# A change to a kernel

A Trainium2 kernel in Tile. Each change is traced through the code before it is run; then its result is given, and at the end why.

## The inputs

From the reference program:

~~~python
D_MODEL = 1024
BATCH = 1
SEQ = 512
DEPTH = 1
CONV_A_WIDTH = 512
CONV_A_K = 3
DN_HEADS = 8
DN_DK = 128
DN_DV = 128
DN_CONV_K = 5
CHUNK = 64
DN_QK = DN_HEADS * DN_DK
DN_VW = DN_HEADS * DN_DV
N_BRANCH = 2
D_FF = 2816
N_MOD = 9
EPS = 1e-6
SPLIT_SIZES = (
    CONV_A_WIDTH,
    CONV_A_WIDTH,
    CONV_A_WIDTH,
    2 * DN_QK + DN_VW,
    DN_VW,
    4 * DN_HEADS,
    N_BRANCH * D_MODEL,
)
IN_COLS = sum(SPLIT_SIZES)
SPLIT_OFFSETS = tuple(int(v) for v in np.cumsum(SPLIT_SIZES)[:-1])
kernel_name = "bidir_hybrid_conv_gdn_macaron_adaln"
_drawn_inputs = setup_inputs
def setup_inputs(seed: int = 0) -> dict:
    key = jax.random.key(seed)
    ks = jax.random.split(key, 24)
    L = DEPTH
    f32 = jnp.float32
    def nrm(k, shape, fan_in):
        return jax.random.normal(k, shape, f32) * (fan_in ** -0.5)
    def gain(k, shape):
        return 1.0 + 0.02 * jax.random.normal(k, shape, f32)
    def a_log(k):
        return jnp.log(jax.random.uniform(k, (L, DN_HEADS), f32, minval=1.0, maxval=16.0))
    def dt_bias(k):
        dt = jnp.exp(jax.random.uniform(k, (L, DN_HEADS), f32,
                                        minval=math.log(1e-3), maxval=math.log(1e-1)))
        return dt + jnp.log(-jnp.expm1(-dt))
    return {
        "x": jax.random.normal(ks[0], (BATCH, SEQ, D_MODEL), f32),
        "c": jax.random.normal(ks[1], (BATCH, D_MODEL), f32),
        "w_ada": nrm(ks[2], (L, D_MODEL, N_MOD * D_MODEL), D_MODEL),
        "b_ada": 0.02 * jax.random.normal(ks[3], (L, N_MOD * D_MODEL), f32),
        "norm_ffn1": gain(ks[4], (L, D_MODEL)),
        "w_ffn1_up": nrm(ks[5], (L, D_MODEL, 2 * D_FF), D_MODEL),
        "w_ffn1_down": nrm(ks[6], (L, D_FF, D_MODEL), D_FF),
        "norm_mix": gain(ks[7], (L, D_MODEL)),
        "w_in": nrm(ks[8], (L, D_MODEL, IN_COLS), D_MODEL),
        "conv_a": nrm(ks[9], (L, CONV_A_K, CONV_A_WIDTH), CONV_A_K),
        "conv_dn": nrm(ks[10], (L, DN_CONV_K, 2 * DN_QK + DN_VW), DN_CONV_K),
        "a_log_fwd": a_log(ks[11]),
        "dt_bias_fwd": dt_bias(ks[12]),
        "a_log_bwd": a_log(ks[13]),
        "dt_bias_bwd": dt_bias(ks[14]),
        "dn_norm": gain(ks[15], (L, DN_DV)),
        "w_a_out": nrm(ks[16], (L, CONV_A_WIDTH, D_MODEL), CONV_A_WIDTH),
        "w_b_out": nrm(ks[17], (L, DN_VW, D_MODEL), DN_VW),
        "w_out": nrm(ks[18], (L, D_MODEL, D_MODEL), D_MODEL),
        "norm_ffn2": gain(ks[19], (L, D_MODEL)),
        "w_ffn2_up": nrm(ks[20], (L, D_MODEL, 2 * D_FF), D_MODEL),
        "w_ffn2_down": nrm(ks[21], (L, D_FF, D_MODEL), D_FF),
        "norm_final": gain(ks[22], (D_MODEL,)),
    }
def setup_inputs(seed=0):
    import zlib
    import numpy as np
    out = dict(_drawn_inputs(seed))
    spreads = {}
    factors = {'norm_ffn1': 5.49,
     'norm_mix': 2.816,
     'a_log_bwd': 2.843,
     'dn_norm': 45.808,
     'norm_ffn2': 22.89,
     'norm_final': 7.839}
    for name, (base, spread) in spreads.items():
        noise = np.random.default_rng([zlib.crc32(name.encode()), seed]).standard_normal(out[name].shape)
        drawn = base * np.exp(spread * noise) if base else spread * noise
        out[name] = __import__('jax').numpy.asarray(drawn.astype(out[name].dtype))
    for name, factor in factors.items():
        out[name] = (out[name] * factor).astype(out[name].dtype)
    return out
~~~

## The kernel

This version passes the check below.

~~~python
from contextlib import ExitStack
import concourse.bass as bass
import concourse.tile as tile
from concourse import mybir
from concourse._compat import with_exitstack
F32 = mybir.dt.float32
F32R = mybir.dt.float32r
I32 = mybir.dt.int32
ACT = mybir.ActivationFunctionType
ALU = mybir.AluOpType
AX = mybir.AxisListType
PSUM = bass.MemoryType.PSUM
DRAM = bass.MemoryType.DRAM
P = 128
T = 512
D = 1024
KT = D // P
FF = 2816
FT = FF // P
NC = T // P
H = 8
EPS = 1e-6
WOFF = 1000
@with_exitstack
def tile_layer(
    ctx: ExitStack,
    tc: tile.TileContext,
    xT,
    cT,
    w_ada,
    b_ada,
    norms,
    dnn,
    w1u,
    w1d,
    w_in,
    w_ba,
    cva,
    cvd,
    hp,
    w_ao,
    w_bo,
    w_o,
    w2u,
    w2d,
    out,
):
    nc = tc.nc
    pe, act, dve, pool = nc.tensor, nc.scalar, nc.vector, nc.gpsimd
    def open_pool(stack, name, bufs=1, **kw):
        return stack.enter_context(tc.tile_pool(name=name, bufs=bufs, **kw))
    const = open_pool(ctx, "const")
    wraw = open_pool(ctx, "wraw", bufs=4)
    wsp = open_pool(ctx, "wsp", bufs=2)
    upool = open_pool(ctx, "upool")
    big = open_pool(ctx, "big")
    sm = {}
    psum = open_pool(ctx, "psum", bufs=3, space=PSUM)
    psx = open_pool(ctx, "psx", bufs=1, space=PSUM)
    psum_ch = open_pool(ctx, "psum_ch", bufs=3, space=PSUM)
    def bank(tag="acc", pool_=None):
        return (pool_ or psum).tile([P, 512], F32, tag=tag, name=tag)
    ones = const.tile([P, P], F32, name="ones")
    pool.memset(ones[:], 1.0)
    ident = const.tile([P, P], F32, name="ident")
    pool.affine_select(out=ident[:], in_=ones[:], pattern=[[-1, P]], compare_op=ALU.is_equal,
                       fill=0.0, base=0, channel_multiplier=1)
    tri = const.tile([P, 2, P], F32, name="tri")
    pool.affine_select(out=tri[:, 0, :], in_=ones[:], pattern=[[1, P]], compare_op=ALU.is_ge,
                       fill=0.0, base=0, channel_multiplier=-1)
    pool.affine_select(out=tri[:, 1, :], in_=ones[:], pattern=[[-1, P]], compare_op=ALU.is_ge,
                       fill=0.0, base=0, channel_multiplier=1)
    mhalf = const.tile([P, 32], F32, name="mhalf")
    pool.memset(mhalf[:], -0.5)
    c_sb = const.tile([P, KT], F32, name="c_sb")
    nc.sync.dma_start(c_sb[:], cT)
    b_sb = const.tile([P, 72], F32, name="b_sb")
    nc.scalar.dma_start(b_sb[:], b_ada)
    nw = const.tile([P, 4, KT], F32, name="nw")
    nc.scalar.dma_start(nw[:], norms)
    dn_w = const.tile([P, 1], F32, name="dn_w")
    nc.scalar.dma_start(dn_w[:], dnn)
    cva_sb = const.tile([P, 4, 3], F32, name="cva_sb")
    nc.scalar.dma_start(cva_sb[:], cva)
    cvd_sb = const.tile([P, 24, 5], F32, name="cvd_sb")
    nc.scalar.dma_start(cvd_sb[:], cvd)
    hp_sb = const.tile([P, 2, 16], F32, name="hp_sb")
    nc.scalar.dma_start(hp_sb[:], hp.unsqueeze(0).to_broadcast([P, 2, 16]))
    h = big.tile([P, KT, T], F32, tag="big", name="h")
    nc.sync.dma_start(h[:, 0:4, :], xT[:, 0:4, :])
    nc.scalar.dma_start(h[:, 4:8, :], xT[:, 4:8, :])
    cs = const.tile([P, KT], F32, name="cs")
    act.activation(out=cs[:], in_=c_sb[:], func=ACT.Silu)
    mod = const.tile([P, 72], F32, name="mod")
    ga = const.tile([P, 3, KT], F32, name="ga")
    def ada_block(n):
        acc = sm["p"].tile([P, 512], F32, tag="t", name="ada")
        for q in range(4):
            raw = wraw.tile([P, 2, 512], F32, tag="raw", name="raw")
            nc.sync.dma_start(raw[:], w_ada[n, q])
            for i in range(2):
                k = 2 * q + i
                if k == 0:
                    dve.tensor_scalar(out=acc[:], in0=raw[:, i, :], scalar1=cs[:, 0:1], scalar2=None,
                                      op0=ALU.mult)
                else:
                    dve.scalar_tensor_tensor(out=acc[:], in0=raw[:, i, :], scalar=cs[:, k : k + 1],
                                             in1=acc[:], op0=ALU.mult, op1=ALU.add)
        ps = bank("tp", psx)
        for i in range(4):
            pe.matmul(ps[:, i : i + 1], acc[:, i * P : (i + 1) * P], ones[:, 0:1], start=True, stop=True)
        dve.tensor_tensor(out=mod[:, 4 * n : 4 * n + 4], in0=ps[:, 0:4], in1=b_sb[:, 4 * n : 4 * n + 4],
                          op=ALU.add)
    def mod_scale(i):
        dve.scalar_tensor_tensor(out=ga[:, i, :], in0=mod[:, 24 * i + 8 : 24 * i + 16], scalar=1.0,
                                 in1=nw[:, i, :], op0=ALU.add, op1=ALU.mult)
    def mod_gate(i):
        dve.tensor_scalar(out=mod[:, 24 * i + 16 : 24 * i + 24], in0=mod[:, 24 * i + 16 : 24 * i + 24],
                          scalar1=0.5, scalar2=None, op0=ALU.mult)
    def weight(src, nk, eng=None):
        with tc.high_priority(WOFF):
            raw = wraw.tile([P, nk, P], F32, tag="raw", name="raw")
            (eng or nc.sync).dma_start(raw[:], src)
            hi = wsp.tile([P, nk, P], F32R, tag="hi", name="hi")
            act.copy(hi[:], raw[:])
            lo = wsp.tile([P, nk, P], F32R, tag="lo", name="lo")
            dve.tensor_sub(lo[:], raw[:], hi[:].bitcast(F32))
        return hi, lo
    def product(ps, w, rhs, k0, nk, first, last):
        (wh, wl), (rh, rl) = w, rhs
        for k in range(nk):
            a, b = first and k == 0, last and k == nk - 1
            pe.matmul(ps[:], wh[:, k, :], rl[:, k0 + k, :], start=a, stop=False)
            pe.matmul(ps[:], wh[:, k, :], rh[:, k0 + k, :], start=False, stop=False)
            pe.matmul(ps[:], wl[:, k, :], rh[:, k0 + k, :], start=False, stop=b)
    def split(hi, lo, src):
        act.copy(hi, src)
        dve.tensor_sub(lo, src, hi.bitcast(F32))
    def square_in(ssum, hk, k):
        if k == 0:
            act.activation(out=ssum[:], in_=hk, func=ACT.Square)
        else:
            sq = sm["p"].tile([P, T], F32, tag="sq", name="sq")
            act.activation(out=sq[:], in_=hk, func=ACT.Square)
            dve.tensor_add(ssum[:], ssum[:], sq[:])
    def rstd_bcast(ssum):
        ps = bank("tp", psx)
        for i in range(NC):
            pe.matmul(ps[:, i : i + 1], ssum[:, i * P : (i + 1) * P], ones[:, 0:1], start=True, stop=True)
        ms = sm["p"].tile([P, NC], F32, tag="ms", name="ms")
        dve.tensor_scalar(out=ms[:], in0=ps[:, 0:NC], scalar1=1.0 / D, scalar2=EPS, op0=ALU.mult,
                          op1=ALU.add)
        rs = sm["p"].tile([P, NC], F32, tag="rs", name="rs")
        pool.tensor_tensor(out=rs[:], in0=ms[:], in1=mhalf[:, 0:NC], op=ALU.pow)
        diag = sm["p"].tile([P, NC, P], F32, tag="sq", name="diag")
        for i in range(NC):
            dve.tensor_scalar(out=diag[:, i, :], in0=ident[:], scalar1=rs[:, i : i + 1], scalar2=None,
                              op0=ALU.mult)
        bc = bank("tp", psx)
        pe.matmul(bc[:], ones[:], diag[:].rearrange("p a b -> p (a b)"), start=True, stop=True)
        return bc
    def modulated(h, ssum, i):
        uh = upool.tile([P, KT, T], F32R, tag="uh", name="uh")
        ul = upool.tile([P, KT, T], F32R, tag="ul", name="ul")
        bc = rstd_bcast(ssum)
        for k in range(KT):
            t = sm["p"].tile([P, T], F32, tag="t", name="t")
            sh = mod[:, 24 * i + k : 24 * i + k + 1]
            dve.scalar_tensor_tensor(out=t[:], in0=h[:, k, :], scalar=ga[:, i, k : k + 1], in1=bc[:],
                                     op0=ALU.mult, op1=ALU.mult)
            act.activation(out=uh[:, k, :], in_=t[:], func=ACT.Identity, bias=sh)
            dve.scalar_tensor_tensor(out=ul[:, k, :], in0=t[:], scalar=sh, in1=uh[:, k, :].bitcast(F32),
                                     op0=ALU.add, op1=ALU.subtract)
        return uh, ul
    def ffn(st, u, h, wu, wd, gate0, ssum, hook=None):
        gp = open_pool(st, "gp")
        tp = open_pool(st, "ftp", bufs=2)
        gh = gp.tile([P, FT, T], F32R, name="gh")
        gl = gp.tile([P, FT, T], F32R, name="gl")
        for j in range(FT):
            ps = []
            for s in range(2):
                w = weight(wu[2 * j + s], KT)
                ps.append(bank())
                product(ps[-1], w, u, 0, KT, True, True)
            if hook:
                hook(j)
            sa = tp.tile([P, T], F32, tag="sa", name="sa")
            act.activation(out=sa[:], in_=ps[0][:], func=ACT.Silu)
            dve.tensor_mul(sa[:], sa[:], ps[1][:])
            split(gh[:, j, :], gl[:, j, :], sa[:])
        for m in range(KT):
            ps = bank()
            for k0, nk in ((0, 8), (8, 8), (16, 6)):
                w = weight(wd[m, :, k0 : k0 + nk, :], nk)
                product(ps, w, (gh, gl), k0, nk, k0 == 0, k0 == 16)
            dve.scalar_tensor_tensor(out=h[:, m, :], in0=ps[:], scalar=mod[:, gate0 + m : gate0 + m + 1],
                                     in1=h[:, m, :], op0=ALU.mult, op1=ALU.add)
            square_in(ssum, h[:, m, :], m)
    def mixer(st, u, h, ssum):
        uh, ul = u
        dnc = open_pool(st, "dnc")
        scr = open_pool(st, "scr", bufs=2, space=DRAM)
        hsave = scr.tile([P, KT, T], F32, tag="hsave", name="hsave")
        nc.scalar.dma_start(hsave[:], h[:])
        yb = big.tile([P, H, T], F32, tag="big", name="yb")
        yad = scr.tile([P, 4, T], F32, tag="yad", name="yad")
        def project(i):
            ps = bank()
            product(ps, weight(w_in[i], KT), u, 0, KT, True, True)
            return ps
        with ExitStack() as dd:
            beta = dnc.tile([P, NC, 16], F32, name="beta")
            G = dnc.tile([P, 2, NC, H], F32, name="G")
            eG = dnc.tile([P, 2, NC, H], F32, name="eG")
            dt = open_pool(dd, "dt")
            raw = dt.tile([P, KT, 32], F32, tag="bar", name="bar")
            nc.sync.dma_start(raw[:], w_ba)
            bhi = dt.tile([P, KT, 32], F32R, tag="bah", name="bah")
            blo = dt.tile([P, KT, 32], F32R, tag="bal", name="bal")
            split(bhi[:], blo[:], raw[:])
            ps = bank()
            for k in range(KT):
                pe.matmul(ps[0:32, :], bhi[:, k, :], ul[:, k, :], start=k == 0, stop=False)
                pe.matmul(ps[0:32, :], bhi[:, k, :], uh[:, k, :], start=False, stop=False)
                pe.matmul(ps[0:32, :], blo[:, k, :], uh[:, k, :], start=False, stop=k == KT - 1)
            bat = dt.tile([32, T], F32, tag="bat", name="bat")
            act.copy(bat[:], ps[0:32, :])
            ps = bank("tp", psx)
            for c in range(NC):
                pe.transpose(ps[:, 32 * c : 32 * c + 32], bat[:, P * c : P * c + P], ident[0:32, 0:32])
            tb = ps[:, 0 : 32 * NC].rearrange("p (c x) -> p c x", c=NC)
            act.activation(out=beta[:], in_=tb[:, :, 0:16], func=ACT.Sigmoid)
            x = dt.tile([P, NC, 16], F32, tag="spx", name="spx")
            dve.tensor_tensor(out=x[:], in0=tb[:, :, 16:32],
                              in1=hp_sb[:, 1, :].unsqueeze(1).to_broadcast([P, NC, 16]), op=ALU.add)
            nea = dt.tile([P, 16], F32, tag="nea", name="nea")
            act.activation(out=nea[:], in_=hp_sb[:, 0, :], func=ACT.Exp)
            e = dt.tile([P, NC, 16], F32, tag="spe", name="spe")
            act.activation(out=e[:], in_=x[:], func=ACT.Abs)
            act.activation(out=e[:], in_=e[:], func=ACT.Exp, scale=-1.0)
            s = dt.tile([P, NC, 16], F32, tag="sps", name="sps")
            dve.tensor_scalar(out=s[:], in0=e[:], scalar1=2.0, scalar2=None, op0=ALU.add)
            dve.reciprocal(s[:], s[:])
            dve.tensor_mul(s[:], s[:], e[:])
            s2 = dt.tile([P, NC, 16], F32, tag="sp2", name="sp2")
            dve.tensor_mul(s2[:], s[:], s[:])
            dve.tensor_scalar(out=e[:], in0=s2[:], scalar1=1.0 / 17, scalar2=None, op0=ALU.mult)
            for n in (15, 13, 11, 9, 7, 5, 3):
                dve.scalar_tensor_tensor(out=e[:], in0=e[:], scalar=1.0 / n, in1=s2[:], op0=ALU.add,
                                         op1=ALU.mult)
            dve.scalar_tensor_tensor(out=e[:], in0=e[:], scalar=1.0, in1=s[:], op0=ALU.add, op1=ALU.mult)
            dve.tensor_scalar(out=x[:], in0=x[:], scalar1=0.0, scalar2=None, op0=ALU.max)
            dve.scalar_tensor_tensor(out=x[:], in0=e[:], scalar=2.0, in1=x[:], op0=ALU.mult, op1=ALU.add)
            g = dt.tile([P, 2, NC, H], F32, tag="g", name="g")
            for d in range(2):
                dve.scalar_tensor_tensor(
                    out=g[:, d], in0=x[:, :, d * H : d * H + H], scalar=-1.0,
                    in1=nea[:, d * H : d * H + H].unsqueeze(1).to_broadcast([P, NC, H]),
                    op0=ALU.mult, op1=ALU.mult)
            ps = bank("tp", psx)
            for d in range(2):
                pe.matmul(ps[:, 32 * d : 32 * d + 32], tri[:, d, :], g[:, d].rearrange("p c h -> p (c h)"),
                          start=True, stop=True)
            act.copy(G[:].rearrange("p d c h -> p (d c h)"), ps[:, 0:64])
            act.activation(out=eG[:], in_=G[:], func=ACT.Exp)
            ps = bank("tp", psx)
            pe.transpose(ps[0:64, 0:P], G[:].rearrange("p d c h -> p (d c h)"), ident[:])
            gt = dt.tile([64, P], F32, tag="gt", name="gt")
            act.copy(gt[:], ps[0:64, 0:P])
            grow = scr.tile([2 * NC, H, P], F32, tag="grow", name="grow")
            nc.sync.dma_start(grow[:].rearrange("a h p -> (a h) p"), gt[:])
        with ExitStack() as dn:
            cp = open_pool(dn, "cp", bufs=2)
            slot = open_pool(dn, "slot", bufs=4)
            wk = open_pool(dn, "wk", bufs=2)
            one = open_pool(dn, "one", bufs=1)
            t64 = [[one.tile([P, 8, 64], F32, name=f"t64_{z}") for z in range(2)]]
            fin = [one.tile([P, 8, P], F32, name=f"fin{i}") for i in range(2)]
            for i in range(2):
                pool.memset(t64[0][i][:], 0.0)
                pool.memset(fin[i][:], 0.0)
            def short_conv(i):
                ps = project(12 + i)
                pre = cp.tile([P, T + 4], F32, tag="pre", name="pre")
                pool.memset(pre[:, 0:2], 0.0)
                pool.memset(pre[:, T + 2 : T + 4], 0.0)
                act.copy(pre[:, 2 : T + 2], ps[:])
                acc = cp.tile([P, T], F32, tag="cacc", name="cacc")
                act.activation(out=acc[:], in_=pre[:, 0:T], func=ACT.Copy, scale=cvd_sb[:, i, 0:1])
                for w in range(1, 5):
                    dve.scalar_tensor_tensor(out=acc[:], in0=pre[:, w : w + T], scalar=cvd_sb[:, i, w : w + 1],
                                             in1=acc[:], op0=ALU.mult, op1=ALU.add)
                return acc
            def build(hd):
                s = {}
                cq = short_conv(hd)
                ck = short_conv(8 + hd)
                cv = short_conv(16 + hd)
                qT = wk.tile([P, T], F32, tag="qT", bufs=1, name="qT")
                act.activation(out=qT[:], in_=cq[:], func=ACT.Silu)
                kT = s["kT"] = slot.tile([P, T], F32, tag="kT", name="kT")
                act.activation(out=kT[:], in_=ck[:], func=ACT.Silu)
                vT = wk.tile([P, T], F32, tag="vT", bufs=1, name="vT")
                act.activation(out=vT[:], in_=cv[:], func=ACT.Silu)
                Gb = wk.tile([P, 8, P], F32, tag="Gb", bufs=1, name="Gb")
                nc.sync.dma_start(Gb[:], grow[:, hd, :].unsqueeze(0).to_broadcast([P, 8, P]))
                ss = slot.tile([P, 2, NC], F32, tag="ss", name="ss")
                junk = one.tile([P, P], F32, tag="junk", name="junk")
                def tok(src, dst, sq):
                    ps = bank("tp", psx)
                    for c in range(NC):
                        pe.transpose(ps[:, c * P : c * P + P], src[:, c * P : c * P + P], ident[:])
                    if dst is not None:
                        act.copy(dst[:].rearrange("p c x -> p (c x)"), ps[:])
                    if sq is not None:
                        for c in range(NC):
                            act.activation(out=junk[:], in_=ps[:, c * P : c * P + P], func=ACT.Square,
                                           accum_out=ss[:, sq, c : c + 1])
                kt = s["kt"] = slot.tile([P, NC, P], F32, tag="kt", name="kt")
                tok(kT, kt, 0)
                vt = s["vt"] = slot.tile([P, NC, P], F32, tag="vt", name="vt")
                tok(vT, vt, None)
                tok(qT, None, 1)
                st_ = s["st"] = slot.tile([P, 8, 8], F32, tag="st", name="st")
                dve.tensor_scalar(out=ss[:], in0=ss[:], scalar1=EPS, scalar2=None, op0=ALU.add)
                s["ssq"] = ss
                pool.tensor_tensor(out=st_[:, 0, 0:NC], in0=ss[:, 0], in1=mhalf[:, 0:NC], op=ALU.pow)
                rk = st_[:, 0, 0:NC]
                dve.tensor_mul(st_[:, 1, 0:NC], ss[:, 0], rk)
                rk2 = st_[:, 0, NC : 2 * NC]
                dve.tensor_mul(rk2, rk, rk)
                ns, sb, nr, wj, el = (st_[:, 2], st_[:, 3, 0:NC], st_[:, 4], st_[:, 5], st_[:, 6])
                brk = st_[:, 1, NC : 2 * NC]
                s.update(rk=rk, rki=st_[:, 1, 0:NC], ns=ns, sb=sb, nr=nr, wj=wj, el=el, brk=brk)
                for d in range(2):
                    dve.scalar_tensor_tensor(out=ns[:, d * NC : d * NC + NC], in0=beta[:, :, d * H + hd],
                                             scalar=-1.0, in1=rk2, op0=ALU.mult, op1=ALU.mult)
                    dve.scalar_tensor_tensor(out=nr[:, d * NC : d * NC + NC], in0=eG[:, d, :, hd],
                                             scalar=-1.0, in1=rk, op0=ALU.mult, op1=ALU.mult)
                dve.tensor_scalar(out=sb, in0=ns[:, NC : 2 * NC], scalar1=-1.0, scalar2=None, op0=ALU.mult)
                dve.tensor_mul(brk, beta[:, :, hd], rk)
                for d in range(2):
                    last = (P - 1, 0)[d]
                    dve.tensor_sub(wj[:, d * NC : d * NC + NC], Gb[:, d * NC : d * NC + NC, last],
                                   G[:, d, :, hd])
                    dve.tensor_copy(el[:, d * NC : d * NC + NC], Gb[:, d * NC : d * NC + NC, last])
                act.activation(out=wj, in_=wj, func=ACT.Exp)
                act.activation(out=el, in_=el, func=ACT.Exp)
                dve.tensor_mul(wj[:, NC : 2 * NC], wj[:, NC : 2 * NC], sb)
                E = []
                for d, lim, scale in ((0, ALU.max, -1.0), (1, ALU.min, 1.0), (0, ALU.min, 1.0)):
                    m = wk.tile([P, NC, P], F32, tag="E", bufs=3, name="E")
                    for c in range(NC):
                        dve.tensor_scalar(out=m[:, c, :], in0=Gb[:, d * NC + c, :],
                                          scalar1=G[:, d, c, hd : hd + 1], scalar2=0.0, op0=ALU.subtract,
                                          op1=lim)
                    act.activation(out=m[:], in_=m[:], func=ACT.Exp, scale=scale)
                    E.append(m)
                e1, eb, e2 = E
                pool.affine_select(out=eb[:], in_=eb[:], pattern=[[0, NC], [-1, P]], compare_op=ALU.is_ge,
                                   fill=0.0, base=0, channel_multiplier=1)
                pool.affine_select(out=e2[:], in_=e2[:], pattern=[[0, NC], [1, P]], compare_op=ALU.is_ge,
                                   fill=0.0, base=0, channel_multiplier=-1)
                act.activation(out=Gb[:], in_=Gb[:], func=ACT.Exp)
                qs = s["qs"] = slot.tile([P, 2, T], F32, tag="qs", name="qs")
                pool.tensor_tensor(out=qs[:], in0=Gb[:].rearrange("p (d c) x -> p d (c x)", d=2),
                                   in1=qT[:].unsqueeze(1).to_broadcast([P, 2, T]), op=ALU.mult)
                nl = s["nl"] = slot.tile([P, 2, NC, P], F32, tag="nl", bufs=2, name="nl")
                at = s["at"] = slot.tile([P, 2, NC, P], F32, tag="at", name="at")
                for c2 in range(2):
                    ps = bank("kq", psx)
                    pk = ps[:].rearrange("p (c z x) -> p c z x", c=2, z=2)
                    for i in range(2):
                        c = 2 * c2 + i
                        sl = slice(c * P, c * P + P)
                        pe.matmul(pk[:, i, 0, :], kT[:, sl], kT[:, sl], start=True, stop=True)
                        pe.matmul(pk[:, i, 1, :], kT[:, sl], qT[:, sl], start=True, stop=True)
                    for i in range(2):
                        c = 2 * c2 + i
                        for d, m in ((0, e1), (1, eb)):
                            dve.scalar_tensor_tensor(out=nl[:, d, c, :], in0=pk[:, i, 0, :],
                                                     scalar=ns[:, d * NC + c : d * NC + c + 1],
                                                     in1=m[:, c, :], op0=ALU.mult, op1=ALU.mult)
                    for d, m in ((0, e2), (1, eb)):
                        dve.tensor_tensor(out=at[:, d, 2 * c2 : 2 * c2 + 2, :], in0=pk[:, :, 1, :],
                                          in1=m[:, 2 * c2 : 2 * c2 + 2, :], op=ALU.mult)
                return s
            def invert(heads):
                nb = 32 * len(heads)
                dl = scr.tile([2, P, 8, P], F32, tag="dl", name="dl")
                for i, s in enumerate(heads):
                    nc.sync.dma_start(dl[i], s["nl"][:].rearrange("p d c x -> p (d c) x"))
                A = one.tile([nb, 32, 32], F32, tag="A", name="A")
                for i in range(len(heads)):
                    for b in range(4):
                        lo = 32 * i + 8 * b
                        src = dl[i, 32 * b : 32 * b + 32, :, 32 * b : 32 * b + 32]
                        nc.sync.dma_start(A[lo : lo + 8], src.rearrange("r n x -> n r x"))
                pool.affine_select(out=A[:], in_=A[:], pattern=[[1, 32], [-1, 32]], compare_op=ALU.is_gt,
                                   fill=0.0, base=0, channel_multiplier=0)
                dve.memset(A[:].rearrange("p a b -> p (a b)")[:, 0 : 32 * 32 : 33], 1.0)
                for j in range(1, 31):
                    n = 31 - j
                    tmp = one.tile([nb, 240], F32, tag="tmp", name="tmp")
                    tv = tmp[:, 0 : n * j].rearrange("p (n j) -> p n j", n=n)
                    dve.tensor_tensor(out=tv, in0=A[:, j + 1 : 32, j : j + 1].to_broadcast([nb, n, j]),
                                      in1=A[:, j : j + 1, 0:j].to_broadcast([nb, n, j]), op=ALU.mult)
                    dve.tensor_tensor(out=A[:, j + 1 : 32, 0:j], in0=A[:, j + 1 : 32, 0:j], in1=tv,
                                      op=ALU.add)
                AT = one.tile([nb, 32, 32], F32, tag="AT", name="AT")
                act.copy(AT[:], A[:].rearrange("p a b -> p b a"))
                da = scr.tile([2, P, 32, 32], F32, tag="da", name="da")
                nc.sync.dma_start(da[0, 0:nb], A[:])
                nc.scalar.dma_start(da[1, 0:nb], AT[:])
                for i, s in enumerate(heads):
                    for z in range(2):
                        for b in range(4):
                            lo = 32 * i + 8 * b
                            co = 32 * (b % 2)
                            (nc.sync, nc.scalar)[z].dma_start(
                                t64[0][z][32 * b : 32 * b + 32, :, co : co + 32],
                                da[z, lo : lo + 8].rearrange("n r x -> r n x"))
                    merge(s, t64[0], fin[i])
            def merge(s, tt, f):
                th, tht = tt
                nl = s["nl"][:].rearrange("p d c x -> p (d c) x")
                ps = bank("tp", psx)
                w = one.tile([P, 8, 32], F32, tag="w", name="w")
                for b in range(2):
                    a0, d0 = 64 * b, 64 * b + 32
                    for n in range(8):
                        pe.matmul(ps[a0 : a0 + 32, 32 * n : 32 * n + 32], nl[d0 : d0 + 32, n, a0 : a0 + 32],
                                  tht[d0 : d0 + 32, n, 32:64], start=True, stop=True)
                    act.copy(w[a0 : a0 + 32].rearrange("p a b -> p (a b)"), ps[a0 : a0 + 32, 0:256])
                ps = bank("tp", psx)
                for b in range(2):
                    a0, d0 = 64 * b, 64 * b + 32
                    for n in range(8):
                        pe.matmul(ps[a0 : a0 + 32, 32 * n : 32 * n + 32], th[a0 : a0 + 32, n, 0:32],
                                  w[a0 : a0 + 32, n, :], start=True, stop=True)
                        pe.matmul(ps[d0 : d0 + 32, 32 * n : 32 * n + 32], w[a0 : a0 + 32, n, :],
                                  th[a0 : a0 + 32, n, 0:32], start=True, stop=True)
                    act.copy(tht[a0 : a0 + 32, :, 32:64],
                             ps[a0 : a0 + 32, 0:256].rearrange("p (a b) -> p a b", a=8))
                    act.copy(th[d0 : d0 + 32, :, 0:32],
                             ps[d0 : d0 + 32, 0:256].rearrange("p (a b) -> p a b", a=8))
                w2 = one.tile([64, 8, 64], F32, tag="AT", name="w2")
                ps = bank("tp", psx)
                for n in range(8):
                    pe.matmul(ps[0:64, 64 * n : 64 * n + 64], nl[64:128, n, 0:64], tht[64:128, n, :],
                              start=True, stop=True)
                act.copy(w2[:].rearrange("p a b -> p (a b)"), ps[0:64, :])
                ps = bank("tp", psx)
                for c in range(NC):
                    pe.matmul(ps[0:64, 64 * c : 64 * c + 64], th[0:64, c, :], w2[:, c, :], start=True, stop=True)
                    pe.matmul(ps[64:128, 64 * c : 64 * c + 64], w2[:, NC + c, :], th[0:64, NC + c, :],
                              start=True, stop=True)
                pv = ps[:, 0:256].rearrange("p (a b) -> p a b", a=NC)
                def sc(x, lo):
                    return x[lo : lo + 64].unsqueeze(2).to_broadcast([64, NC, 64])
                brk, rki = s["brk"], s["rki"]
                pool.tensor_tensor(out=f[0:64, 0:NC, 0:64], in0=tht[0:64, 0:NC, :], in1=sc(brk, 0), op=ALU.mult)
                pool.tensor_tensor(out=f[64:128, 0:NC, 64:128], in0=tht[64:128, 0:NC, :], in1=sc(brk, 64),
                                   op=ALU.mult)
                dve.tensor_tensor(out=f[0:64, 0:NC, 64:128], in0=pv[0:64], in1=sc(brk, 0), op=ALU.mult)
                pool.tensor_tensor(out=f[0:64, NC:8, 0:64], in0=th[0:64, NC:8, :], in1=sc(rki, 0), op=ALU.mult)
                pool.tensor_tensor(out=f[64:128, NC:8, 64:128], in0=th[64:128, NC:8, :], in1=sc(rki, 64),
                                   op=ALU.mult)
                dve.tensor_tensor(out=f[64:128, NC:8, 0:64], in0=pv[64:128], in1=sc(rki, 64), op=ALU.mult)
                s["f"] = f
            def scan(hd, s):
                kT, kt, vt, qs, at, f = (s[n] for n in ("kT", "kt", "vt", "qs", "at", "f"))
                ys, Ss = [{}, {}], [{}, {}]
                for step in range(NC):
                    for d in range(2):
                        c = step if d == 0 else NC - 1 - step
                        n = d * NC + c
                        S = Ss[d].get(c)
                        r = vt[:, c, :]
                        if S is not None:
                            ps = bank("ch", chp)
                            pe.matmul(ps[:, 0:P], kT[:, c * P : c * P + P], S[:], start=True, stop=True)
                            rt = wk.tile([P, P], F32, tag="r", name="r")
                            dve.scalar_tensor_tensor(out=rt[:], in0=ps[:, 0:P], scalar=s["nr"][:, n : n + 1],
                                                     in1=r, op0=ALU.mult, op1=ALU.add)
                            r = rt[:]
                        ps = bank("ch", chp)
                        pe.matmul(ps[:, 0:P], f[:, n, :], r, start=True, stop=True)
                        y = ys[d][c] = wk.tile([P, P], F32, tag="y", bufs=8, name="y")
                        if d == 0:
                            act.copy(y[:], ps[:, 0:P])
                        else:
                            act.activation(out=y[:], in_=ps[:, 0:P], func=ACT.Copy, scale=s["sb"][:, c : c + 1])
                        if step < NC - 1:
                            yw = wk.tile([P, P], F32, tag="yw", name="yw")
                            dve.tensor_scalar(out=yw[:], in0=ps[:, 0:P], scalar1=s["wj"][:, n : n + 1],
                                              scalar2=None, op0=ALU.mult)
                            ps = bank("ch", chp)
                            pe.matmul(ps[:, 0:P], kt[:, c, :], yw[:], start=True, stop=True)
                            Sn = Ss[d][c + (1 if d == 0 else -1)] = wk.tile([P, P], F32, tag="S", bufs=6, name="S")
                            if S is None:
                                act.copy(Sn[:], ps[:, 0:P])
                            else:
                                dve.scalar_tensor_tensor(out=Sn[:], in0=S[:], scalar=s["el"][:, n : n + 1],
                                                         in1=ps[:, 0:P], op0=ALU.mult, op1=ALU.add)
                po = bank("kq", psx)
                for c in range(NC):
                    parts = []
                    for d in range(2):
                        if c in Ss[d]:
                            parts.append((qs[:, d, c * P : c * P + P], Ss[d][c][:]))
                        parts.append((at[:, d, c, :], ys[d][c][:]))
                    for i, (a, b) in enumerate(parts):
                        pe.matmul(po[:, c * P : c * P + P], a, b, start=i == 0, stop=i == len(parts) - 1)
                rr = wk.tile([P, 2, NC], F32, tag="rr", name="rr")
                junk = one.tile([P, P], F32, tag="junk", name="junk")
                for c in range(NC):
                    act.activation(out=junk[:], in_=po[:, c * P : c * P + P], func=ACT.Square,
                                   accum_out=rr[:, 0, c : c + 1])
                dve.tensor_scalar(out=rr[:, 1], in0=s["ssq"][:, 1], scalar1=EPS * P, scalar2=None, op0=ALU.mult)
                dve.scalar_tensor_tensor(out=rr[:, 0], in0=rr[:, 0], scalar=1.0 / P, in1=rr[:, 1], op0=ALU.mult,
                                         op1=ALU.add)
                pool.tensor_tensor(out=rr[:, 1], in0=rr[:, 0], in1=mhalf[:, 0:NC], op=ALU.pow)
                on = wk.tile([P, NC, P], F32, tag="on", bufs=1, name="on")
                for c in range(NC):
                    dve.tensor_scalar(out=on[:, c, :], in0=po[:, c * P : c * P + P], scalar1=rr[:, 1, c : c + 1],
                                      scalar2=None, op0=ALU.mult)
                pz = project(36 + hd)
                act.activation(out=yb[:, hd, :], in_=pz[:], func=ACT.Silu)
                ps = bank("tp", psx)
                for c in range(NC):
                    pe.transpose(ps[:, c * P : c * P + P], on[:, c, :], ident[:])
                dve.scalar_tensor_tensor(out=yb[:, hd, :], in0=ps[:], scalar=dn_w[:, 0:1], in1=yb[:, hd, :],
                                         op0=ALU.mult, op1=ALU.mult)
            chp = psum_ch
            prev = None
            for pair in range(4):
                heads = [(hd, build(hd)) for hd in (2 * pair, 2 * pair + 1)]
                invert([s for _, s in heads])
                for hd, s in heads:
                    scan(hd, s)
            for i in range(4):
                pv, pc = project(8 + i), project(4 + i)
                t = cp.tile([P, T + 2], F32, tag="pre", name="prea")
                pool.memset(t[:, 0:1], 0.0)
                pool.memset(t[:, T + 1 : T + 2], 0.0)
                acc = cp.tile([P, T], F32, tag="cacc", name="acca")
                act.copy(acc[:], pv[:])
                dve.tensor_mul(t[:, 1 : T + 1], pc[:], acc[:])
                act.activation(out=acc[:], in_=t[:, 0:T], func=ACT.Copy, scale=cva_sb[:, i, 0:1])
                for w in range(1, 3):
                    dve.scalar_tensor_tensor(out=acc[:], in0=t[:, w : w + T], scalar=cva_sb[:, i, w : w + 1],
                                             in1=acc[:], op0=ALU.mult, op1=ALU.add)
                pb = project(i)
                dve.tensor_mul(acc[:], pb[:], acc[:])
                nc.scalar.dma_start(yad[:, i, :], acc[:])
        with ExitStack() as mg:
            sm["p"] = open_pool(mg, "small2", bufs=2)
            mp = open_pool(mg, "mp")
            mw = open_pool(mg, "mw", bufs=2)
            yah = mp.tile([P, 4, T], F32R, name="yah")
            yal = mp.tile([P, 4, T], F32R, name="yal")
            ybh = mp.tile([P, H, T], F32R, name="ybh")
            ybl = mp.tile([P, H, T], F32R, name="ybl")
            mh = mp.tile([P, KT, T], F32R, name="mh")
            ml = mp.tile([P, KT, T], F32R, name="ml")
            for i in range(4):
                ya = mw.tile([P, T], F32, tag="hm", name="ya")
                nc.scalar.dma_start(ya[:], yad[:, i, :])
                split(yah[:, i, :], yal[:, i, :], ya[:])
            for i in range(H):
                split(ybh[:, i, :], ybl[:, i, :], yb[:, i, :])
            h = big.tile([P, KT, T], F32, tag="big", name="h2")
            for m in range(KT):
                pg = project(44 + m)
                sa = mw.tile([P, T], F32, tag="sa", name="msa")
                act.activation(out=sa[:], in_=pg[:], func=ACT.Sigmoid)
                pa = bank()
                product(pa, weight(w_ao[m], 4), (yah, yal), 0, 4, True, True)
                dve.tensor_mul(sa[:], sa[:], pa[:])
                pg = project(52 + m)
                sb = mw.tile([P, T], F32, tag="sb", name="msb")
                act.activation(out=sb[:], in_=pg[:], func=ACT.Sigmoid)
                pb = bank()
                product(pb, weight(w_bo[m], KT), (ybh, ybl), 0, KT, True, True)
                dve.tensor_mul(sb[:], sb[:], pb[:])
                dve.tensor_add(sa[:], sa[:], sb[:])
                split(mh[:, m, :], ml[:, m, :], sa[:])
            for m in range(KT):
                hm = mw.tile([P, T], F32, tag="hm", name="hm")
                nc.scalar.dma_start(hm[:], hsave[:, m, :])
                ps = bank()
                product(ps, weight(w_o[m], KT), (mh, ml), 0, KT, True, True)
                dve.scalar_tensor_tensor(out=h[:, m, :], in0=ps[:], scalar=mod[:, 40 + m : 41 + m], in1=hm[:],
                                         op0=ALU.mult, op1=ALU.add)
                square_in(ssum, h[:, m, :], m)
        return h
    ssum = const.tile([P, T], F32, name="ssum")
    first = ExitStack()
    sm["p"] = open_pool(first, "small", bufs=2)
    for k in range(KT):
        square_in(ssum, h[:, k, :], k)
    for n in (2, 3, 0, 1):
        ada_block(n)
    mod_scale(0)
    u = modulated(h, ssum, 0)
    rest = [4, 5, 8, 9, 6, 7, 10, 11, 14, 15, 12, 13, 16, 17]
    def hook(j):
        if j < len(rest):
            ada_block(rest[j])
        if j == len(rest):
            mod_gate(0)
            mod_scale(1)
            mod_scale(2)
            mod_gate(2)
    with ExitStack() as st:
        ffn(st, u, h, w1u, w1d, 16, ssum, hook)
    u = modulated(h, ssum, 1)
    first.close()
    with ExitStack() as st:
        h = mixer(st, u, h, ssum)
    sm["p"] = open_pool(ctx, "small3", bufs=2)
    u = modulated(h, ssum, 2)
    with ExitStack() as st:
        ffn(st, u, h, w2u, w2d, 64, ssum)
    bc = rstd_bcast(ssum)
    for k in range(KT):
        y = sm["p"].tile([P, T], F32, tag="t", name="y")
        dve.scalar_tensor_tensor(out=y[:], in0=h[:, k, :], scalar=nw[:, 3, k : k + 1], in1=bc[:],
                                 op0=ALU.mult, op1=ALU.mult)
        nc.sync.dma_start(out[:, k, :], y[:])
def _layout(i):
    import numpy as np
    def a(name):
        return np.asarray(i[name])
    def cols(v):
        return v.reshape(-1, P).T
    def tiles(w):
        k, n = w.shape
        return w.reshape(k // P, P, n // P, P).transpose(2, 1, 0, 3)
    def up(w):
        t = tiles(w)
        return np.stack([t[:FT], t[FT:]], axis=1).reshape(2 * FT, P, KT, P)
    w_in = a("w_in")[0]
    ba = w_in[:, 5632:5664]
    w_in = np.concatenate([w_in[:, :5632], w_in[:, 5664:]], axis=1)
    hp = np.stack([np.concatenate([a("a_log_fwd")[0], a("a_log_bwd")[0]]),
                   np.concatenate([a("dt_bias_fwd")[0], a("dt_bias_bwd")[0]])])
    arrays = {
        "xT": a("x")[0].T.reshape(KT, P, T).transpose(1, 0, 2),
        "cT": cols(a("c")[0]),
        "w_ada": a("w_ada")[0].reshape(4, 2, P, 18, 512).transpose(3, 0, 2, 1, 4),
        "b_ada": cols(a("b_ada")[0]),
        "norms": np.stack([cols(a(n).reshape(-1)) for n in ("norm_ffn1", "norm_mix", "norm_ffn2", "norm_final")],
                          axis=1),
        "dnn": cols(a("dn_norm")[0]),
        "w1u": up(a("w_ffn1_up")[0]),
        "w1d": tiles(a("w_ffn1_down")[0]),
        "w_in": tiles(w_in),
        "w_ba": ba.reshape(KT, P, 32).transpose(1, 0, 2),
        "cva": a("conv_a")[0].reshape(3, 4, P).transpose(2, 1, 0),
        "cvd": a("conv_dn")[0].reshape(5, 24, P).transpose(2, 1, 0),
        "hp": hp,
        "w_ao": tiles(a("w_a_out")[0]),
        "w_bo": tiles(a("w_b_out")[0]),
        "w_o": tiles(a("w_out")[0]),
        "w2u": up(a("w_ffn2_up")[0]),
        "w2d": tiles(a("w_ffn2_down")[0]),
    }
    return {k: np.ascontiguousarray(v) for k, v in arrays.items()}
def kernel(**inputs):
    import numpy as np
    import concourse.bacc as bacc
    from concourse.bass_utils import run_bass_kernel_spmd
    arrays = _layout(inputs)
    nc = bacc.Bacc("TRN2", target_bir_lowering=False, num_devices=1)
    aps = [
        nc.dram_tensor(k, v.shape, mybir.dt.from_np(v.dtype), kind="ExternalInput").ap()
        for k, v in arrays.items()
    ]
    out = nc.dram_tensor("out", (P, KT, T), F32, kind="ExternalOutput").ap()
    with tile.TileContext(nc) as tc:
        tile_layer(tc, *aps, out)
    r = run_bass_kernel_spmd(nc, [arrays], core_ids=[0])
    o = np.asarray(r.results[0]["out"])
    return np.ascontiguousarray(o.transpose(2, 1, 0).reshape(1, T, D))
~~~

## The check

Each version is built for the chip and then run in the instruction-level simulator with its race detector on. The run must end, and the outputs must be finite and agree with the reference within bounds. A version can fail by a data race, a semaphore race, a deadlock, NaN or inf, wrong values, a read of memory that it has not written, or a refusal by the build. The simulator fills memory that was never written with NaN and refuses most reads of bytes that still belong to an earlier tile. Tile gives a tile its slot at its first write; tiles of one tag take their slots in the order in which the code first writes them, while other ready work may be reordered; a deadlock over slots is found when the kernel is built.

## Change 1, to the kernel above

~~~diff
--- before.py
+++ after.py
@@ -292,11 +292,13 @@
                     dve.scalar_tensor_tensor(out=acc[:], in0=pre[:, w : w + T], scalar=cvd_sb[:, i, w : w + 1],
                                              in1=acc[:], op0=ALU.mult, op1=ALU.add)
                 return acc
-            def build(hd):
-                s = {}
+            def build(hd, s):
                 cq = short_conv(hd)
+                yield
                 ck = short_conv(8 + hd)
+                yield
                 cv = short_conv(16 + hd)
+                yield
                 qT = wk.tile([P, T], F32, tag="qT", bufs=1, name="qT")
                 act.activation(out=qT[:], in_=cq[:], func=ACT.Silu)
                 kT = s["kT"] = slot.tile([P, T], F32, tag="kT", name="kT")
@@ -305,6 +307,7 @@
                 act.activation(out=vT[:], in_=cv[:], func=ACT.Silu)
                 Gb = wk.tile([P, 8, P], F32, tag="Gb", bufs=1, name="Gb")
                 nc.sync.dma_start(Gb[:], grow[:, hd, :].unsqueeze(0).to_broadcast([P, 8, P]))
+                yield
                 ss = slot.tile([P, 2, NC], F32, tag="ss", name="ss")
                 junk = one.tile([P, P], F32, tag="junk", name="junk")
                 def tok(src, dst, sq):
@@ -322,6 +325,7 @@
                 vt = s["vt"] = slot.tile([P, NC, P], F32, tag="vt", name="vt")
                 tok(vT, vt, None)
                 tok(qT, None, 1)
+                yield
                 st_ = s["st"] = slot.tile([P, 8, 8], F32, tag="st", name="st")
                 dve.tensor_scalar(out=ss[:], in0=ss[:], scalar1=EPS, scalar2=None, op0=ALU.add)
                 s["ssq"] = ss
@@ -348,6 +352,7 @@
                 act.activation(out=wj, in_=wj, func=ACT.Exp)
                 act.activation(out=el, in_=el, func=ACT.Exp)
                 dve.tensor_mul(wj[:, NC : 2 * NC], wj[:, NC : 2 * NC], sb)
+                yield
                 E = []
                 for d, lim, scale in ((0, ALU.max, -1.0), (1, ALU.min, 1.0), (0, ALU.min, 1.0)):
                     m = wk.tile([P, NC, P], F32, tag="E", bufs=3, name="E")
@@ -366,6 +371,7 @@
                 qs = s["qs"] = slot.tile([P, 2, T], F32, tag="qs", name="qs")
                 pool.tensor_tensor(out=qs[:], in0=Gb[:].rearrange("p (d c) x -> p d (c x)", d=2),
                                    in1=qT[:].unsqueeze(1).to_broadcast([P, 2, T]), op=ALU.mult)
+                yield
                 nl = s["nl"] = slot.tile([P, 2, NC, P], F32, tag="nl", bufs=2, name="nl")
                 at = s["at"] = slot.tile([P, 2, NC, P], F32, tag="at", name="at")
                 for c2 in range(2):
@@ -385,7 +391,7 @@
                     for d, m in ((0, e2), (1, eb)):
                         dve.tensor_tensor(out=at[:, d, 2 * c2 : 2 * c2 + 2, :], in0=pk[:, :, 1, :],
                                           in1=m[:, 2 * c2 : 2 * c2 + 2, :], op=ALU.mult)
-                return s
+                    yield
             def invert(heads):
                 nb = 32 * len(heads)
                 dl = scr.tile([2, P, 8, P], F32, tag="dl", name="dl")
@@ -413,7 +419,9 @@
                 da = scr.tile([2, P, 32, 32], F32, tag="da", name="da")
                 nc.sync.dma_start(da[0, 0:nb], A[:])
                 nc.scalar.dma_start(da[1, 0:nb], AT[:])
-                for i, s in enumerate(heads):
+                return da
+            def place(i, s, da):
+                if True:
                     for z in range(2):
                         for b in range(4):
                             lo = 32 * i + 8 * b
@@ -504,6 +512,7 @@
                             else:
                                 dve.scalar_tensor_tensor(out=Sn[:], in0=S[:], scalar=s["el"][:, n : n + 1],
                                                          in1=ps[:, 0:P], op0=ALU.mult, op1=ALU.add)
+                    yield
                 po = bank("kq", psx)
                 for c in range(NC):
                     parts = []
@@ -513,6 +522,7 @@
                         parts.append((at[:, d, c, :], ys[d][c][:]))
                     for i, (a, b) in enumerate(parts):
                         pe.matmul(po[:, c * P : c * P + P], a, b, start=i == 0, stop=i == len(parts) - 1)
+                yield
                 rr = wk.tile([P, 2, NC], F32, tag="rr", name="rr")
                 junk = one.tile([P, P], F32, tag="junk", name="junk")
                 for c in range(NC):
@@ -526,21 +536,17 @@
                 for c in range(NC):
                     dve.tensor_scalar(out=on[:, c, :], in0=po[:, c * P : c * P + P], scalar1=rr[:, 1, c : c + 1],
                                       scalar2=None, op0=ALU.mult)
-                pz = project(36 + hd)
-                act.activation(out=yb[:, hd, :], in_=pz[:], func=ACT.Silu)
+                yield
                 ps = bank("tp", psx)
                 for c in range(NC):
                     pe.transpose(ps[:, c * P : c * P + P], on[:, c, :], ident[:])
                 dve.scalar_tensor_tensor(out=yb[:, hd, :], in0=ps[:], scalar=dn_w[:, 0:1], in1=yb[:, hd, :],
                                          op0=ALU.mult, op1=ALU.mult)
             chp = psum_ch
-            prev = None
-            for pair in range(4):
-                heads = [(hd, build(hd)) for hd in (2 * pair, 2 * pair + 1)]
-                invert([s for _, s in heads])
-                for hd, s in heads:
-                    scan(hd, s)
-            for i in range(4):
+            def zgate(hd):
+                pz = project(36 + hd)
+                act.activation(out=yb[:, hd, :], in_=pz[:], func=ACT.Silu)
+            def branch_a(i):
                 pv, pc = project(8 + i), project(4 + i)
                 t = cp.tile([P, T + 2], F32, tag="pre", name="prea")
                 pool.memset(t[:, 0:1], 0.0)
@@ -548,6 +554,7 @@
                 acc = cp.tile([P, T], F32, tag="cacc", name="acca")
                 act.copy(acc[:], pv[:])
                 dve.tensor_mul(t[:, 1 : T + 1], pc[:], acc[:])
+                yield
                 act.activation(out=acc[:], in_=t[:, 0:T], func=ACT.Copy, scale=cva_sb[:, i, 0:1])
                 for w in range(1, 3):
                     dve.scalar_tensor_tensor(out=acc[:], in0=t[:, w : w + T], scalar=cva_sb[:, i, w : w + 1],
@@ -555,6 +562,37 @@
                 pb = project(i)
                 dve.tensor_mul(acc[:], pb[:], acc[:])
                 nc.scalar.dma_start(yad[:, i, :], acc[:])
+                yield
+            def weave(*gens):
+                gens = list(gens)
+                while gens:
+                    for g in list(gens):
+                        if next(g, gens) is gens:
+                            gens.remove(g)
+            def chain(*gens):
+                for g in gens:
+                    yield from g
+            def emit(hd):
+                zgate(hd)
+                yield
+            S = [{} for _ in range(H)]
+            weave(build(0, S[0]))
+            weave(build(1, S[1]))
+            for pair in range(4):
+                a, b = 2 * pair, 2 * pair + 1
+                da = invert([S[a], S[b]])
+                zgate(a)
+                if pair < 3:
+                    weave(build(a + 2, S[a + 2]))
+                else:
+                    weave(branch_a(0), branch_a(1))
+                zgate(b)
+                place(0, S[a], da)
+                place(1, S[b], da)
+                if pair < 3:
+                    weave(chain(scan(a, S[a]), scan(b, S[b])), build(b + 2, S[b + 2]))
+                else:
+                    weave(chain(scan(a, S[a]), scan(b, S[b])), chain(branch_a(2), branch_a(3)))
         with ExitStack() as mg:
             sm["p"] = open_pool(mg, "small2", bufs=2)
             mp = open_pool(mg, "mp")
~~~

### Trace

1. The diff, hunk by hunk.
 - `build(hd)` becomes a generator `build(hd, s)` with yields after each `short_conv`, after the `qT/kT/vT/Gb` block, after `tok`, after the `st` block, after `E/qs`, and after each `c2` trip. Pools `slot`, `wk`, `cp`, `psx`.
 - `invert` returns `da`. The copy into `t64` and `merge` move to `place(i, s, da)`.
 - `scan` yields after each step, after the `po` matmuls and after `on`. `project(36 + hd)` with its Silu moves to `zgate`.
 - The branch-a loop body becomes generator `branch_a(i)` with two yields (tags `pre`, `cacc`, `acc`).
 - `weave`, `chain`, the unused `emit`, the list `S`, and a driver in which build(a+2) stands between `invert` and `place`, and build(b+2) is woven with both scans.

2. Python semantics. `weave` uses `next(g, gens) is gens` as its end mark. `gens` is mutated but keeps its identity, and the inner loop walks a copy. A plain `yield` gives None, so nothing ends early. `scan` unpacks `"f"` from `s` at its first `next`, and `place(0,...)` and `place(1,...)` run before the `weave`, whose `merge` ends in `s["f"] = f`. The outer list `S` is shadowed in `scan` by the local `S = Ss[d].get(c)`. In `place`, `if True:` keeps `merge(s, t64[0], fin[i])` at its old indent, outside the `z` loop. Names close.

3. Slot tags with 4 buffers (`kT`, `kt`, `vt`, `ss`, `st`, `qs`, `at`). Pair 0: heads 0 and 1 are live, build(2) takes the third, build(3) the fourth. Pair 1: build(4) needs head 0's slot, whose last readers are in scan(0), already emitted. Pair 2: build(6) needs head 2's, read last in scan(2). At most four heads are live, so four buffers suffice.

4. `nl` has `bufs=2`. nl0 and nl1 fill both. build(2) writes nl2 through `dve.scalar_tensor_tensor(out=nl[:, d, c, :]...)`, yet nl0 is still read in `merge`: `nl[d0 : d0 + 32, n, a0 : a0 + 32]` and `nl[64:128, n, 0:64]`, now emitted after build(2). Is this a cycle? nl2's write waits for merge(0). What merge(0) needs: `t64[0]` filled from `da`; four `tp` banks; tags `w` and `AT`; `st` of head 0; `fin[0]`.
 - `tp`: the tiles ahead of merge(0) are the three of build(2)'s `tok`. They need kT2, vT2, qT2, kt2, vt2, ss2, all first written before nl2 and none dependent on it.
 - `AT`: the preceding tile is `AT` of this `invert`, read by the DMA into `da`.
 - `w`: no tile of build(2) uses the tag.
 - `kq`: the first build(2) bank is held while nl2 waits, but merge takes no `kq`.
 - `fin[0]`: before merge(0) only the memset has touched it; in later pairs its earlier readers belong to the previous pair's scan, emitted earlier.
 None leads back to nl2. merge(0) is ready work and can pass the blocked write, after which nl2 proceeds.

5. Does the scheduler really let later code pass a blocked first write, even on one engine? The starting code already depends on it: `cacc` has 2 buffers, and cv's `act.activation(out=acc[:]...)` needs the slot of cq or ck, whose readers `act.activation(out=qT[:], in_=cq[:]...)` and `act.activation(out=kT[:], in_=ck[:]...)` stand later in the code on the same engine. The rule that other ready work may be reordered covers both. merge(0) uses DMA, PE, ACT, pool and DVE, and each of its instructions has its inputs without nl2.

6. Second-order holds while nl2 waits. kq of `c2=1` waits, qT2 stays held, so qT3 waits, so cq3 keeps its `cacc` slot. The `pre` slots and `acc` banks ahead: cv3's `ps` is released by `act.copy(pre...)` into the `pre` slot freed by cq3's convolution. zgate(1) needs only an `acc` bank and weights. merge(0) takes neither `acc`, `cacc` nor weights. The chain has no back edge.

7. For pairs 1 and 2 the same: nl4 waits for merge(2), nl6 for merge(4). build(3)'s nl3 waits for merge(1), which is earlier in code. merge(1) needs `t64` after merge(0) and `fin[1]`. In pair 3 there is no new `nl`. Slots are in order 0,1,2,3 throughout.

8. The weave of scans and build(3), rounds: 1–4: scan0 steps 0–3 against cq, ck, cv, and the qT block. 5: scan0 `po` matmuls, then `tok`. 6: `rr`/`on`, then `st`. 7: scan0's transpose and yb write, then scan1 step 0 (chain runs on in the same `next`), then E/qs. 8 and 9: scan1 steps 1, 2 against `c2` = 0, 1. 10: step 3, build ends. 11: scan1 `po`.
 `kq` has one buffer: order po0, kq3c0, kq3c1, po1. po0 is held over the yield of round 5, but the build does `tok` there (tag `tp`), and po0's last reader is in round 6, before round 8. Is po1 blocked? kq3c1 is read inside round 9. Closed.

9. `junk`, one buffer: build's tile is written in `tok` (round 5) and last there; scan's in round 6. Its handle is made in the same segment, so no stale handle crosses another write. `tp`: each tile is written and read within one segment in both generators.

10. `y` with 8: scan1's first `y` comes in round 7, after po0's matmuls of round 5 have read scan0's. `S` with 6: three per direction, last read at `po`. `on` and `rr` cross one yield and no build code uses those tags. `ch` has three banks, each consumed within a step.

11. `po` accumulation: the Trainium skill's PSUM page says a `first_mm` clears the written bits of the whole bank over the quadrants. The groups of `po` run one after another inside one segment and the bank is owned by one tile, so no woven matmul falls into an open group there. `product` groups likewise contain no yield and own their `acc` bank.

12. `yb`: zgate(a) and zgate(b) write the Silu before the scan's final `dve.scalar_tensor_tensor(... in1=yb[:, hd, :])` for every pair, pair 3 included. All eight heads get it. yb's first write is now earlier, but h's slot in `big` is still released by the `hsave` DMA, which needs nothing from yb.

13. `t64`, `da`, `dl`: `da` keeps its rows `lo = 32 * i + 8 * b`, i = 0 and 1, as before. Only the diagonal blocks are refilled and the upper zeros remain from the memset, while `merge` rewrites the off-diagonal blocks for each head.

14. `branch_a(0)` and `branch_a(1)` woven: `pre` and `cacc` hold two tiles each, exactly 2 buffers. `acc`: pv0, pc0, pv1 fill three banks; pc1 needs pv0's, freed by `act.copy(acc[:], pv[:])`, whose cacc slot comes free from build(7). Then pb0 and pb1 follow. In pair 3 `chain(branch_a(2), branch_a(3))` has one live at a time beside scans that use neither tag. All `yad` slices 0–3 are written before the merge phase reads them.

15. Space and operands: no new tag or shape, PSUM stays at 3 + 2 + 3 = 8 banks, and no instruction changes its operands.

16. Weighing. The riskiest access is nl2's write in a two-buffer tag before merge(0) in code order. It closes because `merge` needs only `tp`, `w`, `AT`, `da` and earlier tiles, none behind nl2. What remains is a residual chance that the scheduler commits a blocked write too early. The forecast is a pass.

Verdict before the run: it passes the check (chance of passing: 88 in 100).

### Result

The version passed the check.

## Why change 1 passed

A near version deadlocked:

~~~text
DeadlockException: Deadlock detected!
Tile qT_4735 (needed by I-4736, InstActivation from kernel.py::303) is waiting for a slot of tag 'qT' (without tag= or offset=, a tile's tag is its name) of pool 'wk' (bufs=1); all of that tag's slots are held by qT_4299.
Tile cacc_4729 (needed by I-4730, InstActivation from kernel.py::290) is waiting for a slot of tag 'cacc' (without tag= or offset=, a tile's tag is its name) of pool 'cp' (bufs=2); all of that tag's slots are held by cacc_4647, cacc_4688.
[cut]
~~~

From that version to this one:

~~~diff
--- before.py
+++ after.py
@@ -591,7 +591,7 @@
                 place(1, S[b], da)
                 if pair < 3:
-                    weave(scan(a, S[a]), scan(b, S[b]), build(b + 2, S[b + 2]))
+                    weave(chain(scan(a, S[a]), scan(b, S[b])), build(b + 2, S[b + 2]))
                 else:
-                    weave(scan(a, S[a]), scan(b, S[b]), chain(branch_a(2), branch_a(3)))
+                    weave(chain(scan(a, S[a]), scan(b, S[b])), chain(branch_a(2), branch_a(3)))
         with ExitStack() as mg:
             sm["p"] = open_pool(mg, "small2", bufs=2)
~~~

The deciding rule comes from the check's text: tiles of one tag take slots in code order, and a cycle over them is found at build. In `scan`, each head writes 4 steps × 2 directions = 8 tiles of tag `y` with `bufs=8`, and 3 × 2 = 6 of tag `S` with `bufs=6`. All are kept for the `po` matmuls, which follow the fourth step. One head fills both tags exactly.

`chain(scan(a, S[a]), scan(b, S[b]))` keeps this right: b's first `y` comes after a's `po` matmuls. The near version passed the two scans to `weave` separately. After two steps of each, the 8 `y` slots hold four tiles per head. The third step needs a slot that only `po` frees, and `po` needs the later `y` tiles. That is a cycle which no reordering undoes. `S` would likewise need 12 tiles in 6 slots.

The printed message names `qT` and `cacc`, and the rest is cut. Those waits are likely downstream of the stuck scans: a later build stalls holding `qT_4299`, and the next build's `qT_4735` and `cacc_4729` wait behind it. Which pair this is, the message does not show.

On a chip. No chip run of this version is shown, and a pass in the simulator leaves that open.

The trace in hindsight. The forecast was right. Step 10 decided it, with 8 `y` tiles released by po0's matmuls in round 5 before scan1's first in round 7, and three `S` per direction against 6 slots. Two details are false, and neither bears on the outcome. Step 10 says that `on` and `rr` cross one yield, but `rr` is made after the yield that follows the `po` matmuls and last read before the next one, so only `on` crosses a yield. Step 13 says that the upper zeros remain from the memset, which holds only for `th`: in `tht`, `merge` writes the upper blocks and the lower ones stay zero. Steps 4 to 6 rested partly on a belief that ready work passes a blocked first write, in nl2 against `merge`; the clean build settles that doubt for this version. The final step ranked `nl` as riskiest and did not name how exactly full `y` and `S` are, which is where the near version most clearly breaks.

To carry over. When generators are interleaved, count for each tag the tiles kept alive until a late common reader, summed over all generators live at once, and compare with `bufs`. If one generator alone fills the tag, let a second write its tiles of that tag only after that reader, or raise `bufs`.
